# A change to a kernel

A Trainium2 kernel in Tile. Each change is traced through the code before it is run; then its result is given, and at the end why.

## The inputs

From the reference program:

~~~python
D_MODEL = 1024
BATCH = 1
SEQ = 256
DEPTH = 2
EPS = 1e-6
D_FF = 4 * D_MODEL
CONV_CH = D_MODEL // 2
CONV_WIDTH = 31
ATTN_HEAD_DIM = 64
ATTN_HEADS = (D_MODEL // 2) // ATTN_HEAD_DIM
ATTN_WIDTH = ATTN_HEADS * ATTN_HEAD_DIM
MOBA_BLOCK = 256
MOBA_TOP_K = 3
MOBA_Q_CHUNK = 32
AB_IN_WIDTH = 2 * CONV_CH + 3 * ATTN_WIDTH
AB_OUT_WIDTH = CONV_CH + ATTN_WIDTH
LRU_WIDTH = D_MODEL
LRU_HEADS = 8
LRU_BLOCK = LRU_WIDTH // LRU_HEADS
LRU_CONV_WIDTH = 4
LRU_C = 8.0
N_EVEN = (DEPTH + 1) // 2
N_ODD = DEPTH // 2
kernel_name = "hybrid_conformer_moba_rglru_block"
_drawn_inputs = setup_inputs
def setup_inputs(seed: int = 0) -> dict:
    key = jax.random.key(seed)
    ks = iter(jax.random.split(key, 32))
    f32 = jnp.float32
    def nrm(shape, fan_in):
        return jax.random.normal(next(ks), shape, f32) * (fan_in ** -0.5)
    def gain(shape):
        return 1.0 + 0.02 * jax.random.normal(next(ks), shape, f32)
    def bias(shape):
        return 0.01 * jax.random.normal(next(ks), shape, f32)
    x = jax.random.normal(next(ks), (BATCH, SEQ, D_MODEL), f32)
    a_c = jax.random.uniform(next(ks), (N_ODD, LRU_WIDTH), f32, 0.9, 0.999)
    a_base = a_c ** (1.0 / LRU_C)
    lam = jnp.log(a_base) - jnp.log1p(-a_base)
    return {
        "x": x,
        "mix_norm": gain((DEPTH, D_MODEL)),
        "mlp_norm": gain((DEPTH, D_MODEL)),
        "w_up": nrm((DEPTH, D_MODEL, D_FF), D_MODEL),
        "w_down": nrm((DEPTH, D_FF, D_MODEL), D_FF),
        "ab_w_in": nrm((N_EVEN, D_MODEL, AB_IN_WIDTH), D_MODEL),
        "ab_conv_w": nrm((N_EVEN, CONV_WIDTH, CONV_CH), CONV_WIDTH),
        "ab_ln_g": gain((N_EVEN, CONV_CH)),
        "ab_ln_b": bias((N_EVEN, CONV_CH)),
        "ab_w_out": nrm((N_EVEN, AB_OUT_WIDTH, D_MODEL), AB_OUT_WIDTH),
        "c_w_in": nrm((N_ODD, D_MODEL, 2 * LRU_WIDTH), D_MODEL),
        "c_conv_w": nrm((N_ODD, LRU_CONV_WIDTH, LRU_WIDTH), LRU_CONV_WIDTH),
        "c_conv_b": bias((N_ODD, LRU_WIDTH)),
        "c_w_r": nrm((N_ODD, LRU_HEADS, LRU_BLOCK, LRU_BLOCK), LRU_BLOCK),
        "c_b_r": bias((N_ODD, LRU_HEADS, LRU_BLOCK)),
        "c_w_i": nrm((N_ODD, LRU_HEADS, LRU_BLOCK, LRU_BLOCK), LRU_BLOCK),
        "c_b_i": bias((N_ODD, LRU_HEADS, LRU_BLOCK)),
        "c_lambda": lam,
        "c_w_out": nrm((N_ODD, LRU_WIDTH, D_MODEL), LRU_WIDTH),
        "final_norm": gain((D_MODEL,)),
    }
def setup_inputs(seed=0):
    import zlib
    import numpy as np
    out = dict(_drawn_inputs(seed))
    spreads = {}
    factors = {'mix_norm': 2.85,
     'ab_ln_g': 14.1,
     'ab_ln_b': 27.884,
     'c_conv_b': 23.405,
     'c_b_r': 64.0,
     'c_b_i': 81.824,
     'final_norm': 23.476,
     'mlp_norm': 5.207}
    for name, (base, spread) in spreads.items():
        noise = np.random.default_rng([zlib.crc32(name.encode()), seed]).standard_normal(out[name].shape)
        drawn = base * np.exp(spread * noise) if base else spread * noise
        out[name] = __import__('jax').numpy.asarray(drawn.astype(out[name].dtype))
    for name, factor in factors.items():
        out[name] = (out[name] * factor).astype(out[name].dtype)
    return out
~~~

## The kernel

This version passes the check below. Parts that the changes do not touch are left out, as marked.

~~~python
import concourse.bass as bass
import concourse.tile as tile
from concourse import mybir
from concourse._compat import with_exitstack
from concourse.masks import make_identity
F32 = mybir.dt.float32
F32R = mybir.dt.float32r
AF = mybir.ActivationFunctionType
OP = mybir.AluOpType
P = 128
S = 256
D = 1024
KD = D // P
NF = 4096 // P
CONVW = 31
EPS = 1e-6
BIG = 1e30
NRAW = 4
NSPL = 8
ARENA = 10496
WARM, XP, SIDE = 10, 4, (0, 0, 0, 0)
SETS = {AF.Sigmoid: "sigmoid", AF.Exp: "exp", AF.Tanh: "exp", AF.Sqrt: "sqrt", AF.Silu: "silu",
        AF.Gelu_apprx_tanh: "gelu"}
LAT = {"VV": 0.127, "AA": 0.143, "GG": 0.102, "VA": 0.128, "AV": 0.142, "VG": 0.155, "GV": 0.075, "AG": 0.17,
       "GA": 0.075, "TV": 0.196, "TA": 0.197, "VT": 0.26, "AT": 0.28, "GT": 0.26, "TT": 0.0}
FREE = 0.08
PAUSE, RISE = 1.0, 3.6
SWITCH, LOAD = 10.0, 1.3
LIFTS = {"weights": -2.0, "ln": 2.0}
ROUNDS = 10
DMA_START, DMA_DONE, DMA_RATE = 1.7, 1.0, 360e3
class Op:
    __slots__ = ("n", "engs", "calls", "cost", "preds", "succs", "raw", "func", "size", "rank", "left", "ready",
                 "start", "end", "eng", "lift")
class Plan:
    def __init__(self, nc):
        self.nc = nc
        self.ops = []
        self.seen = {}
        self.name = None
        self.engines = {"V": nc.vector, "A": nc.scalar, "G": nc.gpsimd, "T": nc.tensor, "S": nc.sync}
    @staticmethod
    def span(ap):
        if str(ap.space).endswith(bass.MemoryType.DRAM):
            return None
        psum = str(ap.space).endswith(bass.MemoryType.PSUM)
        dims = list(ap.ap)
        pitch, parts = dims[0]
        off = ap.offset
        p0 = off // pitch if pitch else 0
        lo = off % pitch if pitch else off
        hi = lo + sum(abs(s) * (n - 1) for s, n in dims[1:]) + 1
        return (ap.tensor.name, psum, p0, p0 + parts, lo, hi)
    def add(self, engs, calls, outs, ins, cost, func=None, size=0, after=()):
        o = Op()
        o.n, o.engs, o.calls, o.cost, o.func, o.size = len(self.ops), engs, calls, cost, func, size
        o.preds, o.raw, o.succs = set(), set(), []
        o.lift = LIFTS.get(self.name, 0.0) if engs != "T" else 0.0
        for aps, write in ((ins, False), (outs, True)):
            for ap in aps:
                sp = self.span(ap)
                if sp is None:
                    continue
                name, psum, p0, p1, lo, hi = sp
                rec = self.seen.setdefault(name, [])
                keep = []
                for a in rec:
                    q, qw, qe, a0, a1, b0, b1 = a
                    if psum:
                        hit = write or qw or qe != engs or len(engs) > 1
                        if hit and q != o.n:
                            o.preds.add(q)
                            if qw and not write:
                                o.raw.add(q)
                        if write and not qw and hit and p0 <= a0 and p1 >= a1:
                            continue
                        keep.append(a)
                        continue
                    over = a0 < p1 and p0 < a1 and b0 < hi and lo < b1
                    if over and (write or qw) and q != o.n:
                        o.preds.add(q)
                        if qw and not write:
                            o.raw.add(q)
                    if write and p0 <= a0 and p1 >= a1 and lo <= b0 and hi >= b1 and q != o.n:
                        continue
                    keep.append(a)
                if psum:
                    if engs == "T" and write:
                        keep = [a for a in keep if not (a[1] and a[2] == "T")]
                        keep.append((o.n, True, "T", 0, 128, 0, 512))
                    else:
                        keep = [a for a in keep if not (a[0] in o.preds and a[2] != "T")]
                        keep.append((o.n, write, engs, 0, 128, 0, 512))
                else:
                    keep.append((o.n, write, engs, p0, p1, lo, hi))
                self.seen[name] = keep
        for q in after:
            o.preds.add(q.n)
        o.preds.discard(o.n)
        self.ops.append(o)
        return o
    def schedule(self):
        for o in self.ops:
            for q in o.preds:
                self.ops[q].succs.append(o)
        nxt = None
        for o in reversed(self.ops):
            t = max((s.rank + self.lat(o, s) for s in o.succs), default=0.0)
            if o.engs == "T":
                t = max(t, nxt.rank if nxt else 0.0)
                nxt = o
            c = DMA_START + o.size / DMA_RATE if o.engs == "S" else min(o.cost.values())
            o.rank = t + c
        best = None
        for o in self.ops:
            o.rank += o.lift
        for _ in range(ROUNDS):
            end, order = self.forward()
            if best is None or end < best[0]:
                best = (end, [(o, o.eng, o.start) for o in order])
            self.backward()
            for o in self.ops:
                o.rank += o.lift
        self.order = best[1]
    @staticmethod
    def pick(c, now, key):
        return max((o for o in c if o.ready <= now + 1e-9), key=key)
    def switch(self, o, e):
        s = SETS.get(o.func) if e == "A" else None
        return s is not None and s != self.table and not (o.func == AF.Tanh and self.table)
    def begin(self, count):
        self.free = {e: 0.0 for e in "VAGTS"}
        self.cand = {e: [] for e in "VAGTS"}
        self.table = None
        for o in self.ops:
            o.ready, o.left = 0.0, count(o)
    def first(self, dmas):
        best = None
        for e in "TAVGS":
            c = self.cand[e]
            if e == "S":
                c = dmas[:1] if dmas and dmas[0].left == 0 else []
            if c:
                t = max(self.free[e], min(o.ready for o in c))
                if best is None or t < best[0]:
                    best = (t, e, c)
        return best
    def forward(self):
# ... lines 149 to 156 left out
        while len(order) < len(self.ops):
            now, e, c = self.first(dmas)
            o = self.pick(c, now, lambda o: (o.rank - SWITCH * self.switch(o, e), -o.n))
            if e == "G" and len(o.engs) > 1:
                wait = sum(q.cost["V"] for q in cand["V"] if q.engs == "V" and q.ready <= now and q.rank >= o.rank)
                if max(free["V"], now) + wait + o.cost["V"] < now + o.cost["G"]:
                    alone = [q for q in c if len(q.engs) == 1 and q.ready <= now + 1e-9]
                    if not alone:
# ... lines 165 to 194 left out
        return max(o.end for o in order), order
    def backward(self):
# ... lines 197 to 202 left out
        for _ in self.ops:
# ... lines 204 to 216 left out
            cand[e].remove(o)
            for q in o.preds:
                q = self.ops[q]
                q.ready = max(q.ready, o.rank + self.lat(q, o, q.eng, e))
                q.left -= 1
                if not q.left:
                    cand[q.eng].append(q)
    @staticmethod
    def lat(a, b, ea=None, eb=None):
        ea, eb = ea or a.engs[0], eb or b.engs
        if ea == "S":
            return DMA_DONE
        if a.n not in b.raw:
            return 0.0 if ea == eb else FREE
        return LAT.get(ea + eb[0], 0.2)
    def part(self, f):
        def g(*a, **k):
            was, self.name = self.name, f.__name__
            r = f(*a, **k)
            self.name = was
            return r
        return g
    def emit(self):
        self.schedule()
        done = []
        for o, eng, start in self.order:
            o.eng, o.start = eng, start
            r = []
            for method, a, k in o.calls:
                if callable(method):
                    r.append(method(self.engines[o.eng]))
                else:
                    r.append(getattr(self.engines[o.eng], method)(*a, **k))
            done.append((o, r))
        return done
def fsize(ap):
    n = 1
    for d in ap.shape[1:]:
        n *= d
    return n
def is_psum(ap):
    return str(ap.space).endswith(bass.MemoryType.PSUM)
@with_exitstack
def hybrid_trunk(ctx, tc, x, mix_norm, mlp_norm, w_up, w_down, ab_w_in, ab_conv_w, ab_ln_g, ab_ln_b,
                 ab_w_out, c_w_in, c_conv_w, c_conv_b, c_w_r, c_b_r, c_w_i, c_b_i, c_lambda,
                 c_w_out, final_norm, out):
    nc = tc.nc
    plan = Plan(nc)
    sb = ctx.enter_context(tc.tile_pool(name="sb", bufs=1))
    psum = ctx.enter_context(tc.tile_pool(name="psum", bufs=1, space=bass.MemoryType.PSUM))
    ctx.enter_context(tc.manual_schedule())
    def tl(name, shape=(P, S), dt=F32):
        return sb.tile(list(shape), dt, name=name)
    def isap(v):
        return hasattr(v, "ap") and hasattr(v, "tensor")
    def act(out, in_, func, scale=1.0, bias=None, accum=None):
        kw = {}
        ins = [in_]
        c = 0.05 if is_psum(in_) else 0.092
        c += fsize(in_) * 0.000833
        for n, v in (("scale", scale), ("bias", bias)):
            if isap(v):
                ins.append(v)
                c += 0.093
            if v is not None:
                kw[n] = v
        outs = [out]
        if accum is not None:
            kw["accum_out"] = accum
            outs.append(accum)
            c += 0.093
        return plan.add("A", [("activation", (out, in_, func), kw)], outs, ins, {"A": c}, func)
    def vcost(n, fast=False, ap=False):
        return 0.066 + n * (0.00052 if fast else 0.001042) + ((0.105 if fast else 0.062) if ap else 0.0)
    def tt(out, a, b, op, engs="V"):
        n = fsize(out)
        cost = {}
        if "V" in engs:
            cost["V"] = vcost(n)
        if "G" in engs:
            cost["G"] = 0.135 + n * 0.0021
        return plan.add(engs, [("tensor_tensor", (out, a, b), {"op": op})], [out], [a, b], cost)
    def stt(out, a, s, b, op0, op1):
        ins = [a, b] + ([s] if isap(s) else [])
        return plan.add("V", [("scalar_tensor_tensor", (out, a, s, b), {"op0": op0, "op1": op1})], [out], ins,
                        {"V": vcost(fsize(out), ap=isap(s))})
    def ts(out, a, s1, s2, op0, op1=None):
        ins = [a] + [s for s in (s1, s2) if isap(s)]
        kw = {"op0": op0}
        if op1 is not None:
            kw["op1"] = op1
        return plan.add("V", [("tensor_scalar", (out, a, s1, s2), kw)], [out], ins,
                        {"V": vcost(fsize(out), fast=not is_psum(a), ap=len(ins) > 1)})
    def copy(out, a):
        return plan.add("V", [("tensor_copy", (out, a), {})], [out], [a], {"V": vcost(fsize(out), not is_psum(a))})
    def move(out, a, scale=None):
        n, ap, far = fsize(out), scale is not None, not is_psum(a)
        def go(e):
            if e is nc.scalar:
                return e.activation(out, a, AF.Copy, **({"scale": scale} if ap else {}))
            return e.tensor_scalar(out, a, scale, None, op0=OP.mult) if ap else e.tensor_copy(out, a)
        return plan.add("VA", [(go, (), {})], [out], [a] + ([scale] if ap else []),
                        {"V": vcost(n, far, ap), "A": (0.092 if far else 0.05) + n * 0.000833 + 0.093 * ap}, AF.Copy)
    def ttr(out, a, b, scale, init, op0, op1, accum):
        return plan.add("V", [("tensor_tensor_reduce", (out, a, b, scale, init), {"op0": op0, "op1": op1, "accum_out": accum})],
                        [out, accum], [a, b], {"V": vcost(fsize(out)) + 0.01})
    def recip(out, a):
        return plan.add("V", [("reciprocal", (out, a), {})], [out], [a], {"V": 0.063 + fsize(out) * 0.00625})
    def scan(out, a, b):
        return plan.add("V", [("tensor_tensor_scan", (out, a, b, 0.0), {"op0": OP.mult, "op1": OP.add})], [out], [a, b],
                        {"V": 0.063 + fsize(out) * 0.00104})
    def memset(out, v, engs="G"):
        return plan.add(engs, [("memset", (out, v), {})], [out], [], {engs: 0.1 + fsize(out) * 0.0005})
    def mms(items, after=()):
        calls, outs, ins, c = [], [], [], 0.0
        for o, l, r, st, sp in items:
            calls.append(("matmul", (o,), {"lhsT": l, "rhs": r, "start": st, "stop": sp, "skip_group_check": True}))
            outs.append(o)
            ins += [l, r]
            c += max(fsize(r) / 2400.0, 0.0533) * (1 if l.dtype == F32R else 4) + 0.003
        return plan.add("T", calls, outs[:1], ins, {"T": c}, after=after)
    def transposes(items):
        calls = [("transpose", (o, i, d), {}) for o, i, d in items]
        return plan.add("T", calls, [items[0][0]], [i for _, i, _ in items] + [items[0][2]],
                        {"T": 0.109 * len(items)})
    def dma(out, in_, size):
        return plan.add("S", [("dma_start", (out, in_), {})], [out], [in_], {"S": 0.0}, size=size)
    ident = tl("ident", (P, P))
    identr = tl("identr", (P, P), F32R)
    ones = tl("ones", (P, P))
    pcol = tl("pcol", (P, P))
    wcol = tl("wcol", (P, P))
    eps_t = tl("eps", (P, 1))
    qs = tl("qs", (P, 4))
    tiny = tl("tiny", (P, 64))
    raws = [tl(f"raw{i}", (P, 2048)) for i in range(NRAW)]
    ri_raw = tl("ri_raw", (P, 2048))
    whs = [tl(f"wh{i}", (P, KD, P), F32R) for i in range(NSPL)]
    wls = [tl(f"wl{i}", (P, KD, P), F32R) for i in range(NSPL)]
    xT = [tl(f"xT{k}") for k in range(KD)]
    rstd, ssum, sumb = tl("rstd"), tl("ssum"), tl("sumb")
    arena = tl("arena", (P, ARENA))
    top = [0]
    def ar(*shape):
        n = 1
        for d in shape:
            n *= d
        assert top[0] + n <= ARENA, top[0] + n
        a = arena[:, top[0]:top[0] + n]
        top[0] += n
        if len(shape) == 2:
            a = a.rearrange("p (a b) -> p a b", a=shape[0])
        return a
    pools = {}
    def rot(tag, n=None, shape=(P, S), dt=F32):
        if tag not in pools:
            pools[tag] = [[tl(f"{tag}{i}", shape, dt) for i in range(n)], 0]
        p = pools[tag]
        t = p[0][p[1] % len(p[0])]
        p[1] += 1
        return t
    def arot(tag, n, size):
        if tag not in pools:
            pools[tag] = [[ar(size) for _ in range(n)], 0]
        return rot(tag)
    banks = {"a": [psum.tile([P, 512], F32, name=f"bank_a{i}") for i in range(4)],
             "b": [psum.tile([P, 512], F32, name=f"bank_b{i}") for i in range(4)]}
    bank_at = {"a": 0, "b": 0}
    def bank(tag):
        t = banks[tag][bank_at[tag] % len(banks[tag])]
        bank_at[tag] += 1
        return t
    pieces, units = [], []
    homes, split = [], []
    def piece(kind, ap, whole=True):
        homes.append(ri_raw if kind == "ri" else raws[sum(h is not ri_raw for h in homes) % NRAW])
        split.append(not whole)
        pieces.append((kind, ap))
        units.extend([(len(pieces) - 1, 0), (len(pieces) - 1, 1)])
        return [len(units) - 2, len(units) - 1]
    def cols(w, c, whole=True):
        return piece("c", w.rearrange("(k p) c -> p k c", p=P)[:, :, c * P:(c + 2) * P], whole)
    def rows(ap, whole=True):
        return piece("r", ap, whole)
    taken = [0, 0, 0]
    got = {}
    def load(n, lo=0, hi=KD):
        taken[1] = n + 1
        kind, ap = pieces[n]
        if kind == "ri":
            for j, w in enumerate((c_w_r, c_w_i)):
                dma(homes[n][:, j * 1024:(j + 1) * 1024].rearrange("p (k c) -> p k c", k=KD),
                    w[0].rearrange("h i j -> i h j"), P * 4096)
        else:
            dst = homes[n].rearrange("p (a b) -> p a b", a=ap.shape[1])
            if kind == "r":
                dma(dst, ap, P * 8192)
            else:
                dma(dst[:, lo:hi], ap[:, lo:hi], P * 8192 * (hi - lo) // KD)
    @plan.part
    def weights(u):
        while taken[0] <= u:
            v = taken[0]
            n, j = units[v]
            taken[0] += 1
            while taken[1] <= n:
                load(taken[1])
            if pieces[n][0] == "c":
                src = homes[n].rearrange("p (k c) -> p k c", k=KD)[:, :, j * P:(j + 1) * P]
            else:
                src = homes[n][:, j * 1024:(j + 1) * 1024].rearrange("p (k c) -> p k c", k=KD)
            if not split[n]:
                got[v] = src
                continue
            wh, wl = whs[taken[2] % NSPL], wls[taken[2] % NSPL]
            taken[2] += 1
            for h in range(2):
                q = slice(h * KD // 2, (h + 1) * KD // 2)
                move(wh[:, q], src[:, q])
                tt(wl[:, q], src[:, q], wh[:, q].bitcast(F32), OP.subtract, "VG")
            got[v] = (wh, wl)
        return got[u]
    w_in = ab_w_in[0]
    wv = w_in.rearrange("(k p) c -> p k c", p=P)[:, :, 2048:2560]
    u_gate, u_val, u_q, u_k = [], [], [], []
    for us in (((u_gate, 4), (u_val, 0)), ((u_q, 8), (u_k, 12))):
        for c in (0, 2):
            for u, at in us:
                u += cols(w_in, at + c)
    u_v = rows(wv[:, 0:4]) + rows(wv[:, 4:8])
    wo = ab_w_out[0].rearrange("(k p) c -> p k c", p=P)
    u_o = {}
    for k in (4, 6, 0, 2):
        u_o[k], u_o[k + 1] = rows(wo[:, k:k + 2])
    LAG, TAIL = 4, 4
    def mlp_units(layer):
        up, dn = [], []
        wd = w_down[layer].rearrange("(f p) c -> p f c", p=P)
        for f in range(0, NF + LAG, 2):
            if f < NF:
                up += cols(w_up[layer], f, False)
            if f >= LAG:
                dn += rows(wd[:, f - LAG:f - LAG + 2], False)
        return up, dn
# ... lines 461 to 482 left out
    R = lambda ap: ap.rearrange("a (b p) -> (a b) p", p=P)
# ... lines 484 to 488 left out
    def load_x(i):
        dma(xrow[i], xsrc[:, :, i * D // XP:(i + 1) * D // XP], 2 * P * 4096 // XP)
# ... lines 491 to 500 left out
    for _ in range(WARM):
        mms([(warm[:, :P], ones, ones, True, True)])
    memset(prow, 0.0)
    memset(wrow, 0.0)
    dma(wrow[:CONVW * 4], R(ab_conv_w[0]), 63488)
    col0 = {"mix": 0}
    r0 = 16
    for name, ap, n in (("mlp", R(mlp_norm), 16), ("lng", R(ab_ln_g), 4), ("lnb", R(ab_ln_b), 4),
                        ("cw", R(c_conv_w[0]), 32), ("cb", R(c_conv_b), 8), ("br", c_b_r[0], 8),
                        ("bi", c_b_i[0], 8), ("lam", R(c_lambda), 8)):
        dma(prow[r0:r0 + n], ap, n * 512)
        col0[name] = r0
        r0 += n
    def par(name, c):
        i = col0[name] + c
        return pcol[:, i:i + 1]
    def project(dst, u, xs):
        w = weights(u)
        for k in range(KD):
            mms([(dst, w[:, k, :], xs[k], k == 0, k == KD - 1)])
    def project_wide(b, u, xs):
        w = weights(u)
        for k in range(KD):
            mms([(b, w[0][:, k, :], xs[k][2], k == 0, False), (b[:, :S], w[1][:, k, :], xs[k][0], False, k == KD - 1)])
    def split_act(src, scale, tag, bufs, engs="VG"):
        t = rot(tag, bufs, (P, 2 * S), F32R)
        h, lo = t[:, :S], t[:, S:]
        if scale is None:
            move(h, src)
            tt(lo, src, h.bitcast(F32), OP.subtract, engs)
        else:
            move(h, src, scale)
            stt(lo, src, scale, h.bitcast(F32), OP.mult, OP.subtract)
        return h, lo, t
    def scaled(src, scale):
        t = rot("xg", KD)
        move(t, src, scale)
        return t
    def residual_chunk(k, acc, gname, g0, xs):
        tt(xT[k], acc, xT[k], OP.add)
        g = par(gname, g0 + k)
        xs[k] = scaled(xT[k], g) if gname == "mix" else split_act(xT[k], g, "x", KD)
        if k in (0, KD - 2):
            act(ssum if k == 0 else sumb, xT[k], AF.Square)
        else:
# ... lines 546 to 549 left out
            else:
                tt(sumb, sumb, sq, OP.add)
    def finish_norm():
        tt(ssum, ssum, sumb, OP.add, "VG")
        b = bank("b")
        mms([(b[:, :S], ones, ssum, True, True)])
        act(rstd, b[:, :S], AF.Sqrt, scale=1.0 / D, bias=eps_t)
        recip(rstd, rstd)
    xs = {}
    def x_chunk(k):
        b = bank("a")
        transposes([(b[:, t * P:(t + 1) * P], xrow[k * XP // KD][:, t, k % (KD // XP) * P:(k % (KD // XP) + 1) * P], ident) for t in range(2)])
        xs[k] = scaled(b[:, :S], par("mix", k))
        move(xT[k], b[:, :S])
    for k in range(KD):
        x_chunk(k)
    vgb = {c: (bank("b"), bank("b")) for c in range(2)}
    for k in range(KD):
        for c in range(2):
            for b, u in zip(vgb[c], (u_gate[c], u_val[c])):
                mms([(b[:, :S], weights(u)[:, k, :], xs[k], k == 0, k == KD - 1)])
    rcol = tiny[:, 0:2]
    for t in range(2):
        act(scr, xall[:, :, t], AF.Square, accum=rcol[:, t:t + 1])
    act(rcol, rcol, AF.Sqrt, scale=1.0 / D, bias=eps_t)
    recip(rcol, rcol)
    for t in range(2):
        ts(diag[:, t], ident, rcol[:, t:t + 1], None, OP.mult)
    memset(z[:, :, :CONVW - 1], 0.0)
    def gate_unit(c):
        vgb[c] = (bank("b"), bank("b"))
        project(vgb[c][0][:, :S], u_gate[c], xs)
    def gate_tail(c):
        gt = gts[c % 2]
        tt(gt, vgb[c][0][:, :S], rstd, OP.mult)
        act(gt, gt, AF.Sigmoid)
    def val_unit(c):
        project(vgb[c][1][:, :S], u_val[c], xs)
    def val_tail(c):
        tt(gts[c % 2], gts[c % 2], rstd, OP.mult, "VG")
        tt(z[:, c, CONVW - 1:], vgb[c][1][:, :S], gts[c % 2], OP.mult)
        aside = SIDE[c]
        for j in range(CONVW):
            src = z[:, c, j:j + S]
            w = wcol[:, j * 4 + c:j * 4 + c + 1]
            if j < aside:
                t = yside[c % 2] if j == 0 else prod[j % 3]
                act(t, src, AF.Copy, scale=w)
                if j:
                    tt(yside[c % 2], yside[c % 2], t, OP.add, "G")
            elif j == aside:
                ts(y[c], src, w, None, OP.mult)
            else:
                stt(y[c], src, w, y[c], OP.mult, OP.add)
        if aside:
            tt(y[c], y[c], yside[c % 2], OP.add, "VG")
    b = bank("a")
    for t in range(2):
        mms([(b[:, t * P:(t + 1) * P], ones, diag[:, t], t == 0, True)])
    transposes([(b[:, 256:384], wrow, ident)])
    transposes([(b[:, 384:512], prow, ident)])
    copy(rstd, b[:, :S])
    copy(wcol, b[:, 256:384])
    copy(pcol[:, 16:], b[:, 400:512])
    for c in range(2):
        gate_tail(c)
        val_tail(c)
    top[0] = base0
    dist = d = ar(S)
    def iota(e):
        e.iota(d[:, :P], pattern=[[-1, P]], base=P, channel_multiplier=1, allow_small_or_imprecise_dtypes=True)
        e.iota(d[:, P:], pattern=[[-1, P]], base=0, channel_multiplier=1, allow_small_or_imprecise_dtypes=True)
        return e.affine_select(d[:, P:], d[:, P:], pattern=[[-1, P]], compare_op=OP.is_ge, fill=BIG, base=0,
                               channel_multiplier=1)
    plan.add("G", [(iota, (), {})], [dist], [], {"G": 0.9})
    for h in range(8):
        c, r = divmod(h, 2)
        memset(qs[64 * r:64 * r + 64, c:c + 1], -0.125 * 2.0 ** (h + 1))
    vt = ar(2, 512)
    qT = [ar(S) for c in range(4)]
    kT = [ar(S) for c in range(4)]
    mean = ar(S)
    def qk_unit(u, dst, scale):
        b = bank("b")
        project(b[:, :S], u, xs)
        stt(dst, b[:, :S], scale, rstd, OP.mult, OP.mult)
    pT, oB, pr, mx, dens = {}, {}, {}, {}, {}
    def scores(h):
        c, r0 = divmod(h, 2)
        r = slice(64 * r0, 64 * r0 + 64)
        b = bank("b")
        mms([(b[:, :S], qT[c][r, P:], kT[c][r, :], True, True)])
# ... lines 642 to 653 left out
    def probs_t(h):
        b = bank("b")
        transposes([(b[:, P:S], pr[h][:, :P], ident), (b[:, S:384], pr[h][:, P:S], ident),
                    (b[:, :P], pr[h][:, S:384], ident)])
        t = arot("pT", 4, 384)
        move(t, b[:, :384])
        pT[h] = t
    def pv(h):
# ... lines 662 to 665 left out
        up, lo = (oB[c][:, u * P + 64 * r:u * P + 64 * r + 64] for u in range(2))
# ... lines 667 to 677 left out
        mx[4 + c] = arot("mo", 4, S)
        move(mx[4 + c], b[:, :S])
    for c in range(2, 4):
        gate_unit(c)
# ... lines 682 to 687 left out
        if c < 2:
            scores(c)
    for h in range(2):
        probs_t(h)
        scores(2 + h)
    probs_t(2)
    probs_t(3)
    bv2 = [bank("a"), bank("a")]
    for i in range(4):
        w = weights(u_v[i]).rearrange("p (a b) c -> p a (b c)", a=2)
        for a in range(2):
            k = 2 * i + a
            for t in range(2):
                mms([(bv2[t], xs[k][:, t * P:(t + 1) * P], w[:, a, :], k == 0, k == KD - 1)])
    for t in range(2):
        move(vt[:, t, :], bv2[t], rcol[:, t:t + 1])
    scores(4)
    pv(0)
    pv(1)
# ... lines 707 to 712 left out
    scores(7)
    @plan.part
    def ln():
        tt(mean, y[0], y[1], OP.add, "VG")
        tt(mean, mean, y[2], OP.add, "VG")
        b = bank("b")
        mms([(b[:, :S], ones, mean, True, False)])
# ... lines 720 to 722 left out
        for c in range(4):
            tt(y[c], y[c], mean, OP.subtract, "VG")
            act(sq[c], y[c], AF.Square)
            if c % 2:
                tt(sq[c - 1], sq[c - 1], sq[c], OP.add, "VG")
        b = bank("b")
        mms([(b[:, :S], ones, ssum, True, False)])
        mms([(b[:, :S], ones, sumb, False, True)])
        act(mean, b[:, :S], AF.Sqrt, scale=1.0 / 512, bias=eps_t)
        recip(mean, mean)
        for c in range(4):
            tt(y[c], y[c], mean, OP.mult, "VG")
            act(y[c], y[c], AF.Silu, scale=par("lng", c), bias=par("lnb", c))
            mx[c] = y[c]
    def accumulators():
        t = [bank("a") for _ in range(4)]
        return [t[c // 2][:, (c % 2) * S:(c % 2 + 1) * S] for c in range(KD)]
    def out_mm(acc, c, w, xp, start, stop):
        if not isinstance(w, tuple):
            return mms([(acc, w[:, c, :], xp, start, stop)])
        mms([(acc, a[:, c, :], b, start and n == 0, stop and n == 2)
             for n, (a, b) in enumerate(((w[0], xp[0]), (w[0], xp[1]), (w[1], xp[0])))])
    def out_rows(accs, u, xp, first):
        w = weights(u)
        for c in range(KD):
            out_mm(accs[c], c, w, xp, first and c % 2 == 0, False)
    def out_cols(accs, us, xps, done):
        ws = [weights(u) for u in us]
        for c0 in range(0, KD, 2):
            for c in (c0, c0 + 1):
                for i, (w, xp) in enumerate(zip(ws, xps)):
                    out_mm(accs[c], c, w, xp, False, i == len(us) - 1)
            done(c0)
            done(c0 + 1)
    def next_norm(accs, gname, g0, new):
        return lambda c: residual_chunk(c, accs[c], gname, g0, new)
    accs = accumulators()
    out_rows(accs, u_o[4], mx[4], True)
    pv(4)
    pv(5)
# ... lines 763 to 770 left out
    xs = {}
    out_cols(accs, [u_o[c] for c in range(4)], [mx[c] for c in range(4)], next_norm(accs, "mlp", 0, xs))
    def mlp(layer, xs, row_out):
        hid, held = {}, []
        for f in range(NF + LAG):
# ... lines 776 to 802 left out
    accs, us, hs = mlp(0, xs, None)
    xs = {}
# ... lines 805 to 812 left out
    act(e, e, AF.Exp, scale=-1.0)
# ... lines 814 to 828 left out
    for t in xps:
        memset(t[:, :3], 0.0)
    xc, gi, gr, ga, ym = {}, {}, {}, {}, {}
    def xr_proj(c):
        b = bank("b")
        project(b[:, :S], u_xr[c], xs)
        return b
    def xr_tail(c, b):
        xp = xps[c % 2]
        tt(xp[:, 3:], b[:, :S], rstd, OP.mult)
        t = ar(S)
        ts(t, xp[:, 0:S], par("cw", c), par("cb", c), OP.mult, OP.add)
        for j in range(1, 4):
            stt(t, xp[:, j:j + S], par("cw", j * KD + c), t, OP.mult, OP.add)
        xc[c] = t
    def gates(c):
        wri = (weights(u_r), weights(u_i))
        b = bank("b")
        r, i = arot("gr", 8, S), arot("gi", 8, S)
        for n, (w, dst, name) in enumerate(zip(wri, (r, i), ("br", "bi"))):
            mms([(b[:, n * S:(n + 1) * S], w[:, c, :], xc[c], n == 0, True)])
        for n, (dst, name) in enumerate(((r, "br"), (i, "bi"))):
            act(dst, b[:, n * S:(n + 1) * S], AF.Sigmoid, bias=par(name, c))
        gr[c], gi[c] = r, i
    def recur_a(c):
        a = arot("ga", 8, S)
        act(a, gr[c], AF.Exp, scale=neg8[:, c:c + 1])
        act(gr[c], gr[c], AF.Tanh, scale=pos8[:, c:c + 1])
        a2 = arot("a2", 2, S)
        tt(a2, a, a, OP.mult, "VG")
        stt(gr[c], a2, 1.0, gr[c], OP.add, OP.mult)
        tt(gi[c], gi[c], xc[c], OP.mult, "VG")
        ga[c] = a
    def recur_b(c):
        act(gr[c], gr[c], AF.Sqrt)
    def recur_c(c):
        tt(gi[c], gi[c], gr[c], OP.mult, "VG")
        scan(xc[c], ga[c], gi[c])
    def gate_chunk(c):
        b = bank("b")
        project(b[:, :S], u_gt[c], xs)
        g = arot("gg", 4, S)
        tt(g, b[:, :S], rstd, OP.mult)
        ym[c] = g
    def gate_out(c):
        act(ym[c], ym[c], AF.Gelu_apprx_tanh)
        tt(gi[c], ym[c], xc[c], OP.mult, "VG")
        mx[c] = gi[c]
# ... lines 877 to 916 left out
    xs = {}
# ... lines 918 to 921 left out
    dma(gfin, bass.AP(tensor=final_norm.tensor, offset=final_norm.offset, ap=[[0, P], [1, D]]), P * 4096)
    blocks = []
    def down_mm(block, w, hp, first, last):
        t, c0, c1, b = block
        s = slice(t * P, (t + 1) * P)
        wh, wl = (q.rearrange("p a b -> p (a b)")[:, c0:c1] for q in w)
        mms([(b[:, :c1 - c0], p[:, s], q, first and n == 0, last and n == 2)
             for n, (p, q) in enumerate(((hp[0], wh), (hp[1], wh), (hp[0], wl)))])
    xsp = {}
    def down_rows(u, hp, d):
# ... lines 932 to 937 left out
        if 4 <= d < 20:
# ... lines 939 to 941 left out
            for bt, c0, c1, b in blocks:
                if bt == t and c0 <= k * P < c1:
                    mms([(b[:, k * P - c0:(k + 1) * P - c0], q[:, t * P:(t + 1) * P], identr, False, False)
                         for q in xsp[k][:2]])
    _, us, hs = mlp(1, xs, down_rows)
    ws = [weights(u) for u in us]
    fcol = tiny[:, 40:56].rearrange("p (t n) -> p t n", t=2)
    o_dst = out[0].rearrange("(t p) d -> p t d", p=P)
    for n, block in enumerate(blocks):
        t, c0, c1, b = block
        xg, fc = xg2[t], fcol[:, t]
        for i in range(len(us)):
            down_mm(block, ws[i], hs[i], False, i == len(us) - 1)
        part = fc[:, n % 2 if n < 2 else n - 2:][:, :1]
        act(fsq[:, :c1 - c0], b[:, :c1 - c0], AF.Square, accum=part)
        tt(xg[:, c0:c1], b[:, :c1 - c0], gfin[:, c0:c1], OP.mult)
        if c1 < D:
            ts(fc[:, 4:5], part, 1.0 / D, EPS if c0 == 0 else fc[:, 4:5], OP.mult, OP.add)
            continue
        act(fc[:, 5:6], part, AF.Sqrt, scale=1.0 / D, bias=fc[:, 4:5])
        recip(fc[:, 6:7], fc[:, 5:6])
        for h in (slice(0, 512), slice(512, D)):
            move(xg[:, h], xg[:, h], fc[:, 6:7])
            dma(o_dst[:, t, h], xg[:, h], P * 2048)
    hybrid_trunk.plan = plan.emit()
_INS = ['x', 'mix_norm', 'mlp_norm', 'w_up', 'w_down', 'ab_w_in', 'ab_conv_w', 'ab_ln_g', 'ab_ln_b',
        'ab_w_out', 'c_w_in', 'c_conv_w', 'c_conv_b', 'c_w_r', 'c_b_r', 'c_w_i', 'c_b_i', 'c_lambda',
        'c_w_out', 'final_norm']
_OUTS = [((1, 256, 1024), 'float32')]
def kernel(**inputs):
    import numpy as _np
    import concourse.bacc as _bacc
    import concourse.tile as _tile
    from concourse import mybir as _mybir
    from concourse.bass_utils import run_bass_kernel_spmd as _run
    nc = _bacc.Bacc("TRN2", target_bir_lowering=False, num_devices=1)
    arrays, args = {}, []
    for name in _INS:
        a = _np.ascontiguousarray(inputs[name])
        arrays[f"in_{name}_dram"] = a
        args.append(nc.dram_tensor(f"in_{name}_dram", a.shape, _mybir.dt.from_np(a.dtype), kind="ExternalInput").ap())
    for i, (shape, dtype) in enumerate(_OUTS):
        dt = _mybir.dt.from_np(_np.dtype(dtype))
        args.append(nc.dram_tensor(f"out_{i}_dram", shape, dt, kind="ExternalOutput").ap())
    with _tile.TileContext(nc) as tc:
# ... lines 987 to 991 left out
~~~

## The check

Each version is built for the chip and then run in the instruction-level simulator with its race detector on. The run must end, and the outputs must be finite and agree with the reference within bounds. A version can fail by a data race, a semaphore race, a deadlock, NaN or inf, wrong values, a read of memory that it has not written, or a refusal by the build. The simulator fills memory that was never written with NaN and refuses most reads of bytes that still belong to an earlier tile. Tile gives a tile its slot at its first write; tiles of one tag take their slots in the order in which the code first writes them, while other ready work may be reordered; a deadlock over slots is found when the kernel is built.

## Change 1, to the kernel above

~~~diff
--- before.py
+++ after.py
@@ -15,7 +15,7 @@
 CONVW = 31
 EPS = 1e-6
 BIG = 1e30
-NRAW = 4
+NRAW = 5
 NSPL = 8
 ARENA = 10496
 WARM, XP, SIDE = 10, 4, (0, 0, 0, 0)
@@ -37,6 +37,7 @@
         self.nc = nc
         self.ops = []
         self.seen = {}
+        self.alias = {}
         self.name = None
         self.engines = {"V": nc.vector, "A": nc.scalar, "G": nc.gpsimd, "T": nc.tensor, "S": nc.sync}
     @staticmethod
@@ -62,6 +63,7 @@
                 if sp is None:
                     continue
                 name, psum, p0, p1, lo, hi = sp
+                name = self.alias.get(name, name)
                 rec = self.seen.setdefault(name, [])
                 keep = []
                 for a in rec:
@@ -350,9 +352,12 @@
     qs = tl("qs", (P, 4))
     tiny = tl("tiny", (P, 64))
     raws = [tl(f"raw{i}", (P, 2048)) for i in range(NRAW)]
-    ri_raw = tl("ri_raw", (P, 2048))
-    whs = [tl(f"wh{i}", (P, KD, P), F32R) for i in range(NSPL)]
-    wls = [tl(f"wl{i}", (P, KD, P), F32R) for i in range(NSPL)]
+    whs = [sb.tile([P, KD, P], F32R, name=f"wh{i}", tag=f"wh{i}") for i in range(NSPL)]
+    wls = [sb.tile([P, KD, P], F32R, name=f"wl{i}", tag=f"wl{i}") for i in range(NSPL)]
+    nws = [[sb.tile([P, KD, P], F32, name=f"n{n}{i}", tag=f"{n}{i}") for i in range(NSPL)] for n in ("wh", "wl")]
+    for i in range(NSPL):
+        plan.alias[nws[0][i].tensor.name] = whs[i].tensor.name
+        plan.alias[nws[1][i].tensor.name] = wls[i].tensor.name
     xT = [tl(f"xT{k}") for k in range(KD)]
     rstd, ssum, sumb = tl("rstd"), tl("ssum"), tl("sumb")
     arena = tl("arena", (P, ARENA))
@@ -387,32 +392,46 @@
         bank_at[tag] += 1
         return t
     pieces, units = [], []
-    homes, split = [], []
+    homes, pairs = [], {}
+    turn = {"raw": 0, "pair": 0, "whole": 0}
     def piece(kind, ap, whole=True):
-        homes.append(ri_raw if kind == "ri" else raws[sum(h is not ri_raw for h in homes) % NRAW])
-        split.append(not whole)
+        n = len(pieces)
         pieces.append((kind, ap))
-        units.extend([(len(pieces) - 1, 0), (len(pieces) - 1, 1)])
-        return [len(units) - 2, len(units) - 1]
+        us = [len(units), len(units) + 1]
+        units.extend([(n, 0), (n, 1)])
+        turn["whole"] = turn["whole"] + 1 if whole else 0
+        if turn["whole"] > NRAW:
+            i = turn["pair"] % NSPL
+            turn["pair"] += 1
+            homes.append(tuple(t.rearrange("p a b -> p (a b)") for t in (nws[0][i], nws[1][i])))
+        else:
+            raw = raws[turn["raw"] % NRAW]
+            turn["raw"] += 1
+            homes.append((raw[:, :1024], raw[:, 1024:]))
+        if not whole:
+            for u in us:
+                pairs[u] = turn["pair"] % NSPL
+                turn["pair"] += 1
+        return us
     def cols(w, c, whole=True):
         return piece("c", w.rearrange("(k p) c -> p k c", p=P)[:, :, c * P:(c + 2) * P], whole)
     def rows(ap, whole=True):
         return piece("r", ap, whole)
-    taken = [0, 0, 0]
+    taken = [0, 0]
     got = {}
     def load(n, lo=0, hi=KD):
         taken[1] = n + 1
         kind, ap = pieces[n]
-        if kind == "ri":
-            for j, w in enumerate((c_w_r, c_w_i)):
-                dma(homes[n][:, j * 1024:(j + 1) * 1024].rearrange("p (k c) -> p k c", k=KD),
-                    w[0].rearrange("h i j -> i h j"), P * 4096)
-        else:
-            dst = homes[n].rearrange("p (a b) -> p a b", a=ap.shape[1])
-            if kind == "r":
-                dma(dst, ap, P * 8192)
-            else:
-                dma(dst[:, lo:hi], ap[:, lo:hi], P * 8192 * (hi - lo) // KD)
+        for j, home in enumerate(homes[n]):
+            typed = lambda q: q
+            if kind == "ri":
+                dma(home.rearrange("p (k c) -> p k c", k=KD), typed((c_w_r, c_w_i)[j][0].rearrange("h i j -> i h j")), P * 4096)
+                continue
+            h = ap.shape[1] // 2
+            a, b = (j * h, j * h + h) if kind == "r" else (max(lo, j * h), min(hi, j * h + h))
+            if a < b:
+                dst = home.rearrange("p (a b) -> p a b", a=h)
+                dma(dst[:, a - j * h:b - j * h], typed(ap[:, a:b]), P * 4096 * (b - a) // h)
     @plan.part
     def weights(u):
         while taken[0] <= u:
@@ -421,19 +440,22 @@
             taken[0] += 1
             while taken[1] <= n:
                 load(taken[1])
+            home = homes[n]
             if pieces[n][0] == "c":
-                src = homes[n].rearrange("p (k c) -> p k c", k=KD)[:, :, j * P:(j + 1) * P]
+                src = [home[k // 4].rearrange("p (k c) -> p k c", k=4)[:, k % 4, j * P:(j + 1) * P] for k in range(KD)]
+                half = [home[h].rearrange("p (k c) -> p k c", k=4)[:, :, j * P:(j + 1) * P] for h in range(2)]
             else:
-                src = homes[n][:, j * 1024:(j + 1) * 1024].rearrange("p (k c) -> p k c", k=KD)
-            if not split[n]:
+                t = home[j].rearrange("p (k c) -> p k c", k=KD)
+                src = [t[:, k] for k in range(KD)]
+                half = [t[:, :4], t[:, 4:]]
+            if v not in pairs:
                 got[v] = src
                 continue
-            wh, wl = whs[taken[2] % NSPL], wls[taken[2] % NSPL]
-            taken[2] += 1
+            wh, wl = whs[pairs[v]], wls[pairs[v]]
             for h in range(2):
-                q = slice(h * KD // 2, (h + 1) * KD // 2)
-                move(wh[:, q], src[:, q])
-                tt(wl[:, q], src[:, q], wh[:, q].bitcast(F32), OP.subtract, "VG")
+                q = slice(4 * h, 4 * h + 4)
+                move(wh[:, q], half[h])
+                tt(wl[:, q], half[h], wh[:, q].bitcast(F32), OP.subtract, "VG")
             got[v] = (wh, wl)
         return got[u]
     w_in = ab_w_in[0]
@@ -517,7 +539,7 @@
     def project(dst, u, xs):
         w = weights(u)
         for k in range(KD):
-            mms([(dst, w[:, k, :], xs[k], k == 0, k == KD - 1)])
+            mms([(dst, w[k], xs[k], k == 0, k == KD - 1)])
     def project_wide(b, u, xs):
         w = weights(u)
         for k in range(KD):
@@ -567,7 +589,7 @@
     for k in range(KD):
         for c in range(2):
             for b, u in zip(vgb[c], (u_gate[c], u_val[c])):
-                mms([(b[:, :S], weights(u)[:, k, :], xs[k], k == 0, k == KD - 1)])
+                mms([(b[:, :S], weights(u)[k], xs[k], k == 0, k == KD - 1)])
     rcol = tiny[:, 0:2]
     for t in range(2):
         act(scr, xall[:, :, t], AF.Square, accum=rcol[:, t:t + 1])
@@ -694,7 +716,9 @@
     probs_t(3)
     bv2 = [bank("a"), bank("a")]
     for i in range(4):
-        w = weights(u_v[i]).rearrange("p (a b) c -> p a (b c)", a=2)
+        weights(u_v[i])
+        n, j = units[u_v[i]]
+        w = homes[n][j].rearrange("p (a b) -> p a b", a=2)
         for a in range(2):
             k = 2 * i + a
             for t in range(2):
@@ -739,7 +763,7 @@
         return [t[c // 2][:, (c % 2) * S:(c % 2 + 1) * S] for c in range(KD)]
     def out_mm(acc, c, w, xp, start, stop):
         if not isinstance(w, tuple):
-            return mms([(acc, w[:, c, :], xp, start, stop)])
+            return mms([(acc, w[c], xp, start, stop)])
         mms([(acc, a[:, c, :], b, start and n == 0, stop and n == 2)
              for n, (a, b) in enumerate(((w[0], xp[0]), (w[0], xp[1]), (w[1], xp[0])))])
     def out_rows(accs, u, xp, first):
@@ -846,7 +870,7 @@
         b = bank("b")
         r, i = arot("gr", 8, S), arot("gi", 8, S)
         for n, (w, dst, name) in enumerate(zip(wri, (r, i), ("br", "bi"))):
-            mms([(b[:, n * S:(n + 1) * S], w[:, c, :], xc[c], n == 0, True)])
+            mms([(b[:, n * S:(n + 1) * S], w[c], xc[c], n == 0, True)])
         for n, (dst, name) in enumerate(((r, "br"), (i, "bi"))):
             act(dst, b[:, n * S:(n + 1) * S], AF.Sigmoid, bias=par(name, c))
         gr[c], gi[c] = r, i
~~~

### Trace

1. Hunks, in order.
- `NRAW = 5`: five `raw` tiles instead of four.
- `self.alias = {}` and `name = self.alias.get(name, name)`: the planner's dependency records are merged under one name.
- Tiles: `ri_raw` is removed. `whs[i]`/`wls[i]` get explicit tags `wh{i}`/`wl{i}`, and 16 F32 tiles `nws` take the same tags. `plan.alias` maps `nws` names onto `whs`/`wls`.
- `piece`: homes become pairs of 1024-column halves. After `NRAW` whole pieces in a row, a piece lives in `nws[0][i]`, `nws[1][i]`.
- `load`: one DMA per half. `weights`: `src` is a list of eight [P,128] slices, `half` two 4-block views, and pair indices come from `pairs`.
- `project`, the first gate/val loop, `out_mm`, `gates`: `w[k]` instead of `w[:, k, :]`. The value projection takes `homes[n][j]`.

2. Space. Before: four raws of 8192 bytes plus `ri_raw` of 8192 bytes, 40960 bytes per partition. After: five raws of 8192, again 40960. The `nws` tiles are [P, 8, 128] F32, 4096 bytes, the size of the F32R tile of their tag, and the pool has `bufs=1`, so each tag remains one slot. No growth.

3. Do the half-sized DMAs fill the right bytes? Kind "c": `ap` is [128, 8, 256], h = 4. Half 0 takes k 0..3 into `home` viewed [128, 4, 256]; half 1 takes k 4..7. `src[k]` reads `home[k // 4]`, block `k % 4`, columns `j*P:(j+1)*P`. For k = 5, j = 1 that is half 1, block 1, columns 128..255, which matches. Kind "r" with [128, 2, 1024]: h = 1, half j is row block j, and `t[:, k]` is its k-th 128 columns. For `u_v`, [128, 4, 512], h = 2; `homes[n][j]` viewed (2, 512) gives k = 2i + a. For "ri" half 0 receives `c_w_r` and half 1 `c_w_i`, and `src[c]` is block c. With partial `lo`, `hi`, the `max`/`min` clip keeps the same rows. All reads name bytes loaded under the same home.

4. Are operands legal? The whole-piece weights remain F32, and `xs` in those projections is F32 from `scaled`. The `nws` tiles are F32, so matmul types do not mix. The split path still writes F32R `wh`, `wl`. This closes.

5. Piece counts. The first group is printed: `u_gate`, `u_val` 4 pieces, `u_q`, `u_k` 4, `u_v` 2, `u_o` 4, in all 14 whole pieces. `turn["whole"]` goes 1..14. Pieces 0..4 go to raws 0..4. Pieces 5..13 take `turn["whole"] > NRAW`, with i = 0, 1, ..., 7, then 0 again. So all eight `nws` pairs are written early, and pair 0 twice through the same tile object. `turn["pair"]` is 9.

6. The first MLP: `mlp_units` uses `False` for both `cols` and `rows`. It makes 16 up pieces and 16 down pieces, 64 units. `turn["whole"]` returns to 0 and `pairs[u]` runs 9 % 8 = 1, 2, ..., so all eight `whs` and `wls` tiles are written by `move(wh[:, q], half[h])` and `tt(wl[:, q], ...)`. If the first MLP's pieces follow the first group, `turn["pair"]` ends at 73.

7. The recurrent layer: the declarations lie in lines 461 to 482, left out. The uses are printed: `project(b[:, :S], u_xr[c], xs)`, `project(b[:, :S], u_gt[c], xs)` and `w[c]` in `gates`. These index a list, not a tuple, so the units are whole. With eight chunks of `P` columns, `u_xr` and `u_gt` make 4 pieces each, and the `ri` piece one more. Declared in a row, that is at least 9, past 5: from the sixth on, homes are `nws` tiles again, from i = 73 % 8 = 1. Then the second MLP writes `whs`, `wls` again.

8. Question: does the planner order these reuses? The alias merges records for `nwh`-type and `wh` tiles at columns 0..1023, both tiles having the same pitch. A later `move` into `whs[1]` gets the earlier matmul reads of `nws[0][1]` in `preds`, and a later DMA into `nws[0][1]` gets the reads of `whs[1]`. So the planned order is first `nws` use, first `whs` use, second `nws` use, second `whs` use. No race comes from this side.

9. Question: can Tile give the slot back and forth? The alias lives only in `Plan`; Tile sees two tile objects of one tag with one slot, each created once. A tile takes its slot at its first write and is released after all its accessors. `nws[0][1]` takes slot `wh1` with the DMA of piece 6. Its accessors include the recurrent layer's DMA and matmuls from step 7. `whs[1]` wants the slot at its first write in the first MLP, and must await that release. But the recurrent matmuls depend on the first MLP's results through `xs`, and the planner puts them after it. So `whs[1]`'s first write waits for accesses of `nws[0][1]` that in turn wait for that write.

10. Could another order dissolve this? No new `sb.tile(...)` call is made per use, so the second stay in `nws[0][1]` belongs to the same tile as the first. If `whs[1]` took the slot first, its accessors run to the second MLP and the cycle is the same. The engine queues in `tc.manual_schedule()` follow `plan.order`, which respects the aliased `preds`. Nothing printed breaks the cycle.

11. Would a stale read come instead? That would need the slot to change owner while `nws[0][1]` still has accessors; the release that depends on all accessors forbids it. The slot wait is met before any data is read.

12. Remaining: the PSUM banks, start flags and semaphores are not altered by the hunks; deadlines of the raw rotation are kept by `span` on `raw` tiles, whose halves have separate column ranges. No further fault appears.

13. Weighing. The arithmetic of homes, halves and pairs holds, and space is unchanged. The shared tags with interleaved lifetimes give a wait cycle over slots on every schedule, provided the left-out declarations keep the recurrent layer's whole pieces together, which the printed uses strongly suggest. The forecast is that building the kernel finds the deadlock.

Verdict before the run: it deadlocks (chance of passing: 8 in 100).

### Result

The version deadlocked.

~~~text
DeadlockException: Deadlock detected!
Tile wh1_77 (needed by I-521, InstActivation from kernel.py::318) is waiting for a slot of tag 'wh1' (without tag= or offset=, a tile's tag is its name) of pool 'sb' (bufs=1); all of that tag's slots are held by nwh1_93.
If the tiles on a line above must be live at the same time, raise bufs= for their tag or give some of them another tag.
  line 1010, in kernel: with _tile.TileContext(nc) as tc:
~~~

## Trying a fix

Step 9 found it: `wh1_77`, needed by I-521, waits for the one slot of tag `wh1`, held by `nwh1_93`. A repair must give each stay its own tile, and must make the planner place every access of the earlier tile before any access of its successor.

~~~diff
--- before.py
+++ after.py
@@ -39,4 +39,5 @@
         self.seen = {}
         self.alias = {}
+        self.prior = {}
         self.name = None
         self.engines = {"V": nc.vector, "A": nc.scalar, "G": nc.gpsimd, "T": nc.tensor, "S": nc.sync}
@@ -64,6 +65,11 @@
                     continue
                 name, psum, p0, p1, lo, hi = sp
-                name = self.alias.get(name, name)
+                own = name
+                name = self.alias.get(own, own)
                 rec = self.seen.setdefault(name, [])
+                if own not in self.prior:
+                    self.prior[own] = {a[0] for a in rec}
+                    rec = []
+                o.preds |= self.prior[own]
                 keep = []
                 for a in rec:
@@ -353,10 +359,5 @@
     tiny = tl("tiny", (P, 64))
     raws = [tl(f"raw{i}", (P, 2048)) for i in range(NRAW)]
-    whs = [sb.tile([P, KD, P], F32R, name=f"wh{i}", tag=f"wh{i}") for i in range(NSPL)]
-    wls = [sb.tile([P, KD, P], F32R, name=f"wl{i}", tag=f"wl{i}") for i in range(NSPL)]
-    nws = [[sb.tile([P, KD, P], F32, name=f"n{n}{i}", tag=f"{n}{i}") for i in range(NSPL)] for n in ("wh", "wl")]
-    for i in range(NSPL):
-        plan.alias[nws[0][i].tensor.name] = whs[i].tensor.name
-        plan.alias[nws[1][i].tensor.name] = wls[i].tensor.name
+    seats = {}
     xT = [tl(f"xT{k}") for k in range(KD)]
     rstd, ssum, sumb = tl("rstd"), tl("ssum"), tl("sumb")
@@ -395,4 +396,15 @@
     homes, pairs = [], {}
     turn = {"raw": 0, "pair": 0, "whole": 0}
+    def pair(dt):
+        i = turn["pair"] % NSPL
+        turn["pair"] += 1
+        if i not in seats or seats[i][0] != dt:
+            ts2 = []
+            for n in ("wh", "wl"):
+                t = sb.tile([P, KD, P], dt, name=f"{n}{i}", tag=f"{n}{i}")
+                plan.alias[t.tensor.name] = f"{n}{i}"
+                ts2.append(t)
+            seats[i] = (dt, tuple(ts2))
+        return seats[i][1]
     def piece(kind, ap, whole=True):
         n = len(pieces)
@@ -402,7 +414,5 @@
         turn["whole"] = turn["whole"] + 1 if whole else 0
         if turn["whole"] > NRAW:
-            i = turn["pair"] % NSPL
-            turn["pair"] += 1
-            homes.append(tuple(t.rearrange("p a b -> p (a b)") for t in (nws[0][i], nws[1][i])))
+            homes.append(tuple(t.rearrange("p a b -> p (a b)") for t in pair(F32)))
         else:
             raw = raws[turn["raw"] % NRAW]
@@ -411,6 +421,5 @@
         if not whole:
             for u in us:
-                pairs[u] = turn["pair"] % NSPL
-                turn["pair"] += 1
+                pairs[u] = pair(F32R)
         return us
     def cols(w, c, whole=True):
@@ -452,5 +461,5 @@
                 got[v] = src
                 continue
-            wh, wl = whs[pairs[v]], wls[pairs[v]]
+            wh, wl = pairs[v]
             for h in range(2):
                 q = slice(4 * h, 4 * h + 4)
~~~

Each switch between F32 and F32R now opens a new tile, so no tile returns to a tag after its successor. `prior` puts every recorded access of the old tile before any access of the new one, including a half that is scheduled first. The sixteen tags keep one slot of 4096 bytes each. The remaining risk is a left-out early load that reaches a later stay, or a build rule hidden so far by the deadlock; passing is likelier than not. Chance of passing: 72 in 100.

The patched version passed the check.

The pass confirms that a new tile per switch, with `prior` ordering it behind the old one, closes the wait; the patched version was not run on a chip. It is a cure, and the order added is what the slot release asks for. A write to one half of a new tile can no longer be planned before uses of the old tile's other half. In change 1 the planner's records allowed that order, and it too would keep the slot held. No hunk was tested alone, so the runs do not tell this from the return to an old tile. The try's "must" is too strong: the message also names a higher `bufs=` or another tag, where the space allows it. Also, the left-out loads named as a risk did no harm here.

## Why change 1 failed

The deciding rule is Tile's: a tile takes its slot at its first write and gives it back only after all its accessors, so with `bufs=1` two tile objects of one tag cannot alternate. An alias in the kernel's planner orders instructions but does not split an object's lifetime. Before the change each `whs`, `wls` and `ri_raw` tile had a tag of its own, so no slot had to change hands.

On a chip. The build stops while the instructions are being ordered, so no program exists and nothing reaches a chip.

The trace in hindsight. Step 9 decided it: "Tile sees two tile objects of one tag with one slot, each created once", and the wait follows from the release rule. The message settles its doubt about the slot and bears out the index reached in steps 5 and 6. Steps 6 and 7 rest on left-out declarations for the order of the pieces and for the second stay; step 7's start at 73 % 8 = 1 is not shown by the runs. Step 8 goes too far: the aliased records meet only where columns overlap, so a `move` into one half of `whs[1]` gets no edge from the reads of the other half of `nws[0][1]`, and the whole first `nws` use is not put before the first `whs` use. Steps 3 and 4 on halves and operand types: the patched version keeps the same half layout and operand types, and passes.

To carry over. When two tiles get one tag with `bufs=1`, list all uses of each object in the order in which they are emitted: if their uses alternate and later uses of the one that holds the slot depend on uses of the other, as here through `xs`, the slot cannot change hands, and a name alias in the kernel's own planner does not change that.
